# A change to a kernel

A Trainium2 kernel in raw Bass. Each change is traced through the code before it is run; then its result is given, and at the end why.

## The inputs

From the reference program:

~~~python
D_MODEL = 1024
BATCH = 1
SEQ = 128
DEPTH = 2
DEC_BATCH = 1
DEC_SEQ = 128
PAST_LEN = 128
GRID_W = 64
HEAD_DIM = 64
N_MOD = 6
RMS_EPS = 1e-6
N_ATTN_LAYERS = (DEPTH + 1) // 2
N_REC_LAYERS = DEPTH // 2
A_HEADS = D_MODEL // (2 * HEAD_DIM)
A_KV_HEADS = A_HEADS // 4
WINDOW = 128
ROPE_BASE = 10000.0
QBLK = 128
B_HEADS = D_MODEL // (2 * HEAD_DIM)
NA_ROWS = 8
NA_COLS = 16
C_DIM = D_MODEL // 2
C_SHORT = 3
C_EMB = 33
C_FFN = 64
HYENA_MIN_DECAY = math.log(1e-2) / 1.5
HYENA_MAX_DECAY = math.log(1e-2) / 0.3
D_KDIM = 128
D_VDIM = 128
D_HEADS = (D_MODEL // 2) // D_VDIM
D_CHUNK = 32
N_EXPERTS = 64
TOP_K = 8
D_EXPERT = 256
D_SHARED = 256
ROUTE_SCALE = 2.5
MOE_BLK = 128
A_Q = A_HEADS * HEAD_DIM
A_KV = A_KV_HEADS * HEAD_DIM
B_W = B_HEADS * HEAD_DIM
ATTN_SPLITS = (A_Q, A_KV, A_KV, B_W, B_W, B_W)
ATTN_IN = A_Q + 2 * A_KV + 3 * B_W
D_KTOT = D_HEADS * D_KDIM
D_VTOT = D_HEADS * D_VDIM
REC_SPLITS = (3 * C_DIM, D_KTOT, D_KTOT, D_KTOT, D_VTOT, D_VTOT)
~~~

The reference program's inputs, by name, type and shape:

~~~text
x_prompt: float32 [1, 128, 1024]
x_sample: float32 [1, 128, 1024]
cache_a_k: float32 [1, 1, 128, 2, 64]
cache_a_v: float32 [1, 1, 128, 2, 64]
cache_b_k: float32 [1, 1, 128, 8, 64]
cache_b_v: float32 [1, 1, 128, 8, 64]
state_d_fwd: float32 [1, 1, 4, 128, 128]
state_d_bwd: float32 [1, 1, 4, 128, 128]
c: float32 [1, 1024]
c_ctx: float32 [1024]
w_ada: float32 [2, 1024, 6144]
b_ada: float32 [2, 6144]
norm_mix: float32 [2, 1024]
norm_ffn: float32 [2, 1024]
w_in_attn: float32 [1, 1024, 2304]
w_out_attn: float32 [1, 1024, 1024]
sink_a: float32 [1, 8]
rpb_b: float32 [1, 8, 15, 31]
w_in_rec: float32 [1, 1024, 4096]
w_out_rec: float32 [1, 1024, 1024]
conv_w: float32 [1, 3, 1536]
conv_b: float32 [1, 1536]
filt_w1: float32 [1, 33, 64]
filt_b1: float32 [1, 64]
filt_w2: float32 [1, 64, 64]
filt_b2: float32 [1, 64]
filt_w3: float32 [1, 64, 64]
filt_b3: float32 [1, 64]
filt_freq: float32 [1, 64]
filt_w4: float32 [1, 64, 1024]
d_skip: float32 [1, 512]
lb_fwd: float32 [2, 512]
lb_bwd: float32 [2, 512]
norm_d: float32 [1, 128]
w_router: float32 [2, 1024, 64]
router_bias: float32 [2, 64]
w_gate: float32 [2, 64, 1024, 256]
w_up: float32 [2, 64, 1024, 256]
w_down: float32 [2, 64, 256, 1024]
ws_gate: float32 [2, 1024, 256]
ws_up: float32 [2, 1024, 256]
ws_down: float32 [2, 256, 1024]
final_norm: float32 [1024]
~~~

## The kernel

This version passes the check below. Parts that the changes do not touch are left out, as marked.

~~~python
from contextlib import ExitStack
import math
import numpy as np
import concourse.bass as bass
from concourse import mybir
F32 = mybir.dt.float32
BF16 = mybir.dt.bfloat16
I32 = mybir.dt.int32
U8 = mybir.dt.uint8
U32 = mybir.dt.uint32
ALU = mybir.AluOpType
ACT = mybir.ActivationFunctionType
AX = mybir.AxisListType.X
P = 128
D = 1024
KC = D // P
G = 2
NT = 4
# ... lines 19 to 22 left out
NE, FE = 64, 256
HD = 64
ATTN_IN, REC_IN = 2304, 4096
QA, KA, VA, QB, KB, VB = 0, 512, 640, 768, 1280, 1792
CQ, CF, CI, CG = 1536, 2048, 3072, 3584
GRID_W, NA_COLS = 64, 16
NHD = 4
LEVELS = [64, 32, 16, 8, 4, 2, 1]
MAGIC = 1.5 * 2.0 ** 23
TWO_PI = 2.0 * math.pi
# ... lines 33 to 44 stand in the diff
    out["ident"] = np.eye(P)
    out["dup"] = np.repeat(np.eye(P)[:, 0:2 * N_ADA], 2, axis=1)
    out["dup"] = np.concatenate([out["dup"], np.zeros((P, ROWS))], axis=1)
# ... lines 48 to 58 left out
        return np.concatenate(blocks, axis=1)
# ... lines 60 to 73 left out
    lo, hi = math.log(1e-2) / 1.5, math.log(1e-2) / 0.3
# ... lines 75 to 81 left out
    pos = np.stack([t // GRID_W, t % GRID_W], axis=1)
# ... lines 83 to 85 left out
    cs = np.clip(col - NA_COLS // 2, 0, GRID_W - NA_COLS)
    ok = (col[None, :] >= cs[:, None]) & (col[None, :] < cs[:, None] + NA_COLS)
    out["namask"] = np.where(ok, 0.0, -BIG)
    out["flip"] = (t[:, None] // GRID_W == t[None, :] // GRID_W) & (t[:, None] % GRID_W + t[None, :] % GRID_W == GRID_W - 1)
# ... lines 90 to 95 stand in the diff
        place[k] = (at, at + a.shape[1])
        at += a.shape[1]
    masks = [((t[:, None] // m) ^ 1) == (t[None, :] // m) for m in LEVELS] + [np.eye(P) > 0]
    return (place, np.concatenate(list(out.values()), axis=1).astype(np.float32),
            np.concatenate(masks, axis=1).astype(np.float32))
def trunk_kernel(nc, A, out, place):
    stages = []
# ... lines 103 to 121 left out
        return 2 if kind in ("mod", "in") else 1
# ... lines 123 to 125 left out
    for l in range(2):
        if l == 1:
            stages += [("hTmix1", 4)] + [(("gate", i, 1), 1) for i in range(8)]
            stages += [(("p1", i), 2) for i in range(4)] + [("hyena", 4), (("p1", 4), 2), ("hyenaI", 2), (("p1", 5), 2), (("p1", 6), 2)]
            for g in range(G):
                stages += [(f"glaT{g}", 3)] + [(("E", g, n), 1) for n in range(8)]
                stages += [(("p1", 7), 2)] if g == 0 else []
                for lev in range(8):
                    stages += [(("S", g, lev), 1)]
                    stages += [(("E", g, 8 + 2 * lev + n), 1) for n in range(2)] if lev < 4 else []
                stages += [(f"glaO{g}", 1)]
# ... lines 137 to 143 stand in the diff
        n_jobs += n
    AJ = {(kind, u): J[kind, u, 1] for kind, u in ATT}
# ... lines 146 to 149 left out
    with ctx:
        def sb(name, shape, dt=F32):
            return ctx.enter_context(nc.sbuf_tensor(name, shape, dt))
        def sem(name):
            return ctx.enter_context(nc.semaphore(name))
# ... lines 155 to 158 left out
        xn = sb("xn", [P, G, D])
# ... lines 160 to 164 left out
        wk = big[:, 20480:32768]
# ... lines 166 to 168 left out
        mod = sb("mod", [P, 2, 4, KC, G])
        gain = sb("gain", [P, 4, KC])
        wr = sb("wr", [P, KC, NE])
# ... lines 172 to 186 stand in the diff
        fsm = sb("fsm", [64, 4])
        nd = sb("nd", [P, P])
        gsave = sb("gsave", [P, 512])
        banks = [ctx.enter_context(nc.psum_tensor(f"bank{i}", [P, 512], F32)) for i in range(8)]
        def cs(name, a=0, n=None):
            lo, hi = place[name]
            return cst[:, lo + a:(lo + a + n if n is not None else hi)]
        ident = cs("ident")
# ... lines 195 to 209 left out
        PQA, PQB, SQA, SQR, SQB, PKB, SKB, CKB, PKA, SKA, CKA = 0, 4, 8, 12, 16, 20, 24, 28, 32, 33, 34
# ... lines 211 to 224 left out
        E = wk[:, 0:8192].rearrange("p (r h l t) -> p r h l t", r=2, h=NHD, l=8)
# ... lines 226 to 229 left out
        QK = hT[:, :, :].rearrange("p (b a h) t -> p b a (h t)", b=2, a=2)
        gu_slot = [big[:, k * 4096:(k + 1) * 4096].rearrange("p (a c f) -> p a c f", a=2, c=KC) for k in range(U)]
        d_slot = [big[:, 16384 + k * 2048:16384 + (k + 1) * 2048].rearrange("p (c n) -> p c n", c=2) for k in range(U)]
        xb = wk[:, 4096:7168].bitcast(BF16).rearrange("p (g a c t) -> p g a c t", g=G, a=3, c=KC)
        hg = wk[:, 7168:7168 + 2 * KC * P].rearrange("p (b c t) -> p b c t", b=2, c=KC)
        sgs = wk[:, 9216:9472]
# ... lines 236 to 246 stand in the diff
        sgd = wk[:, 10496:11008]
        fin = wk[:, 0:2048].rearrange("p (g n) -> p g n", g=G)
        fng = wk[:, 2048:3072]
        mm_done = sem("mm_done")
        ev_done = sem("ev_done")
# ... lines 252 to 265 left out
        gu_in = [[sem(f"gu_in{l}_{k}") for k in range(U)] for l in range(2)]
        d_in = [[sem(f"d_in{l}_{k}") for k in range(U)] for l in range(2)]
# ... lines 268 to 274 left out
        rot_ready, nab_ready = sem("rot_ready"), sem("nab_ready")
        negm_ready, exp_ready, o_ready = sem("negm_ready"), sem("exp_ready"), sem("o_ready")
# ... lines 277 to 289 stand in the diff
        shf_free, z_ready, y_spec_ready = sem("shf_free"), sem("z_ready"), sem("y_spec_ready")
        lbd_ready, lb_ready, fs_ready, f_ready, lf_ready = (
# ... lines 292 to 304 left out
        T = {k: n for n, k in enumerate(sequence)}
# ... lines 306 to 313 left out
                tile_job += [OJ[l][2 + i]]
        def slot(n):
# ... lines 316 to 322 stand in the diff
        YB = [(MB[l][2], MB[l][7]) for l in range(2)]
# ... lines 324 to 326 left out
        def fill(pe, j):
            if j >= 8:
                pe.wait_ge(ev_done, j - 7)
            return banks[j % 8]
        def take(eng, j):
            eng.wait_ge(mm_done, j + 1)
            if j:
                eng.wait_ge(ev_done, j)
            return banks[j % 8]
        def drained(eng, j):
            eng.wait_ge(ev_done, j + 1)
        def decayed(eng, lev, which, parts):
# ... lines 339 to 341 left out
            dst = QK[:, lev % 2, which, :].rearrange("p (h t) -> p h t", h=NHD)
            for src, r, k in parts:
                ins = eng.tensor_tensor(par(dst, k), par(glaT[:, src], k), par(E[:, r, :, lev - 1, :], k), ALU.mult)
# ... lines 345 to 347 left out
        def _(sp):
# ... lines 349 to 362 left out
            def load_gate_up(k, wg, wu, s):
                for i, w in enumerate((wg, wu)):
                    sp.dma_start(gu_slot[k][:, i], w.rearrange("(p c) f -> p c f", c=KC)).then_inc(s, 16)
            def load_down(k, wd, s):
                sp.dma_start(d_slot[k], wd.rearrange("(p c) n -> p c n", c=2)).then_inc(s, 16)
            def of(w, l, e):
                return A[w][l, bass.ds(e, 1)].rearrange("a k n -> (a k) n") if not isinstance(e, int) else A[w][l, e]
            for l in range(2):
                load_tiles(T["in", 1, 3] if l else 0, T["out", l, 1] + 1)
                sp.wait_ge(mm_done, tile_job[T["out", l, 1]] + 1)
                sp.wait_ge(xa_ready, 3 * (l + 1))
# ... lines 374 to 410 stand in the diff
        def _(pool):
            def row(src, n):
# ... lines 413 to 491 left out
        def _(pe):
# ... lines 493 to 751 left out
            def route(g, l):
# ... lines 753 to 759 left out
            def route_sums(l):
                for g in range(G):
                    drained(pe, J["route", g, l])
                    bk = fill(pe, J[f"rsum{l}"] + g)
                    pe.matmul(bk[:, 0:NE], lt[:, g, :], cs("pair"), start=True, stop=True).then_inc(mm_done, 1)
            def tokens(l):
                for g in range(G):
                    for half in range(2):
                        bk = fill(pe, J[f"tok{l}"] + 2 * g + half)
                        for i in range(4):
                            mm = pe.transpose(bk[:, i * P:(i + 1) * P], hT[:, 4 * half + i, g * P:(g + 1) * P], ident)
# ... lines 771 to 783 stand in the diff
                        w = w2[:, c, :].rearrange("p (j f) -> p f j", f=2)[:, f, :]
                        mm = pe.matmul(bk[:, f * 256:(f + 1) * 256], w, hT[:, c, :], start=(c == 0), stop=(c == KC - 1))
# ... lines 786 to 794 left out
            def shared_gate_up(l):
# ... lines 796 to 810 stand in the diff
                        after(pe, oh_ready, base + p + 1)
                        after(pe, sl_ready, base + p - 1)
                    else:
                        after(pe, h_ready, base + p)
                    bk = (tb, gub)[half]
                    for i in range(4):
# ... lines 817 to 853 stand in the diff
                    for g in range(G):
                        for half in range(2):
                            for a in range(3):
# ... lines 857 to 886 stand in the diff
                    pe.wait_ge(acc_read, l + 1)
                    with pe.Fori(0, NE) as e:
                        pe.wait_ge(ov["in"], 48 * e + 48)
                        pe.wait_ge(ov["h"], e)
                        dense_half(gu_slot[0][:, 0], MB[l][0])
                        dense_half(gu_slot[0][:, 1], MB[l][1]).then_inc(ov["gu"], 1)
                        pe.wait_ge(ov["h"], e + 1)
                        pe.wait_ge(ov["add"], 4 * e)
                        dense_down(d_slot[0], ACC[l], ov["y"], True)
            for l in range(2):
# ... lines 897 to 911 left out
                turn_group(J[f"hB{l}"], xn, 1)
# ... lines 913 to 918 stand in the diff
        @block.scalar
        def _(act):
            steps = [0]
            def link(ins):
                steps[0] += 1
                ins.then_inc(act_step, 1)
                act.wait_ge(act_step, steps[0])
            def sumsq(n):
# ... lines 927 to 935 left out
                dst = fin[:, g, :] if n >= 8 else xn[:, g, :]
# ... lines 937 to 1033 left out
            def route(g, l):
                bk = take(act, J["route", g, l])
                act.activation(lt[:, g, :], bk[:, 0:P], ACT.Copy).then_inc(ev_done, 1)
            def route_sums(l):
                for g in range(G):
# ... lines 1039 to 1041 left out
                    act.activation(rt[:, g, 0, :], bk[:, 0:NE], ACT.Sigmoid).then_inc(ev_done, 1)
            def tokens(l):
                for n in range(4):
                    act.wait_ge(mm_done, J[f"tok{l}"] + n + 1)
                    bk = banks[(J[f"tok{l}"] + n) % 8]
                    act.activation(xb[:, n // 2, 0, 4 * (n % 2):4 * (n % 2) + 4, :].rearrange("p c t -> p (c t)"), bk[:, :],
                                   ACT.Copy).then_inc(split_ready, 1)
# ... lines 1049 to 1056 stand in the diff
                    after(act, hga_filled, base + p + 1)
                    act.activation(hg[:, b, 0:4, :], tb[:, :].rearrange("p (c t) -> p c t", c=4), ACT.Copy).then_inc(hga_ev, 1)
                def sig(p):
                    after(act, gu_done, base + p + 1)
                    act.activation(sgs, gub[:, 0:256], ACT.Sigmoid).then_inc(sg_ready, 1)
                def top_parts(p):
                    after(act, sl_ready, base + p + 1)
                    for half in range(2):
                        after(act, y_filled, 2 * (base + p) + half + 1)
                        act.activation(ysp[:, 0, half * 512:(half + 1) * 512], yb[half][:, :], ACT.Copy,
                                       scale=sl[:, 1:2]).then_inc(y1_ready, 1)
                    for half in range(2):
# ... lines 1069 to 1090 stand in the diff
                    with act.Fori(0, NE) as e:
                        act.wait_ge(ov["gu"], e + 1)
# ... lines 1093 to 1146 left out
        def _(dve):
            steps = [0]
            def link(ins):
                steps[0] += 1
                ins.then_inc(dve_step, 1)
                dve.wait_ge(dve_step, steps[0])
# ... lines 1153 to 1320 left out
            def add_out(l):
                drained(dve, J["gate", 7, l])
                for k, (half, g) in enumerate(OUT):
# ... lines 1324 to 1330 left out
                    ins = dve.tensor_tensor(x[:, g, c], x[:, g, c], tmp, ALU.add)
# ... lines 1332 to 1343 left out
            def top8(l):
                drained(dve, J[f"rsum{l}"] + 1)
                sc, bi, best = rt[:, :, 0, :], rt[:, :, 1, :], st[:, 16:32].rearrange("p (g n) -> p g n", g=G)
                link(dve.tensor_tensor(bi, sc, rbias[:, l, :].unsqueeze(1).to_broadcast([P, G, NE]), ALU.add))
                for g in range(G):
                    ins = dve.max(out=best[:, g, :], in_=bi[:, g, :])
                link(ins)
                for g in range(G):
                    ins = dve.match_replace(out=sel[:, g, :], in_to_replace=best[:, g, :], in_values=bi[:, g, :], imm_value=-BIG)
# ... lines 1353 to 1401 stand in the diff
                for n in range(4):
                    g, cc = n // 2, slice(4 * (n % 2), 4 * (n % 2) + 4)
                    part = [xb[:, g, a, cc, :].rearrange("p c t -> p (c t)") for a in range(3)]
                    rem = split[:, g, (n % 2) * 512:(n % 2) * 512 + 512]
                    dve.wait_ge(split_ready, 4 * l + n + 1)
                    bk = take(dve, J[f"tok{l}"] + n)
                    dve.tensor_tensor(rem, bk[:, :], part[0], ALU.subtract).then_inc(ev_done, 1)
# ... lines 1409 to 1414 stand in the diff
                dve.tensor_tensor(sgd, sgd, b0[:, :], ALU.mult).then_inc(step, 1)
# ... lines 1416 to 1426 stand in the diff
                def hidden(p):
                    after(dve, sg_ready, base + p + 1)
                    dve.tensor_tensor(sgs, sgs, gub[:, 0:256], ALU.mult).then_inc(hid_step, 1)
                    after(dve, hid_step, base + p + 1)
                    dve.tensor_tensor(hid.rearrange("p f j -> p j f"), sgs.rearrange("p (j f) -> p j f", f=2),
                                      gub[:, 256:512].rearrange("p (j f) -> p j f", f=2), ALU.mult).then_inc(h_ready, 1)
                def turned(p):
# ... lines 1434 to 1441 stand in the diff
                def low_parts(p):
                    for half in range(2):
                        h = slice(half * 512, (half + 1) * 512)
                        after(dve, y1_ready, 2 * (base + p) + half + 1)
                        dve.scalar_tensor_tensor(out=rem[:, h], in0=yb[half][:, :], scalar=sl[:, 1:2], in1=ysp[:, 0, h],
                                                 op0=ALU.mult, op1=ALU.subtract).then_inc(r_ready, 1)
                    dve.tensor_scalar(back[:, :], cs("slot"), sl[:, 0:1], None, ALU.is_equal)
                    for half in range(2):
                        h = slice(half * 512, (half + 1) * 512)
# ... lines 1451 to 1482 stand in the diff
                        tmp = xn[:, g, h]
                        ins = dve.tensor_tensor(tmp, acc[2 * g + half][:, :], gates[:, g, 1, h], ALU.mult)
                        if g == G - 1 and half:
                            ins.then_inc(acc_read, 1)
# ... lines 1487 to 1492 left out
            def overflow(l):
                ov = OV[l]
# ... lines 1495 to 1520 stand in the diff
                            g, half = i // 2, i % 2
                            h = slice(half * 512, (half + 1) * 512)
                            tmp = xn[:, 0, 512:1024]
                            dve.wait_ge(ov["y"], 4 * e + i + 1)
                            dve.scalar_tensor_tensor(out=tmp, in0=ACC[l][i][:, :], scalar=rest[:, g, bass.ds(e, 1)],
                                                     in1=gates[:, g, 1, h], op0=ALU.mult, op1=ALU.mult).then_inc(ov["add"], 1)
                            dve.wait_ge(ov["add"], 4 * e + i + 1)
                            dve.tensor_tensor(x[:, g, h], x[:, g, h], tmp, ALU.add).then_inc(ov["step"], 1)
# ... lines 1529 to 1646 left out
            for l in range(2):
# ... lines 1648 to 1651 left out
                else:
# ... lines 1653 to 1661 left out
                    gla(0)
# ... lines 1663 to 1670 stand in the diff
_INS = ['x_prompt', 'x_sample', 'cache_a_k', 'cache_a_v', 'cache_b_k', 'cache_b_v', 'state_d_fwd', 'state_d_bwd', 'c',
# ... lines 1672 to 1696 left out
~~~

## The check

Each version is built for the chip and then run in the instruction-level simulator with its race detector on. The run must end, and the outputs must be finite and agree with the reference within bounds. A version can fail by a data race, a semaphore race, a deadlock, NaN or inf, wrong values, a read of memory that it has not written, or a refusal by the build. The simulator fills memory that was never written with NaN and refuses most reads of bytes that still belong to an earlier tile.

## Change 1, to the kernel above

~~~diff
--- before.py
+++ after.py
@@ -33,12 +33,22 @@
 PI_1, PI_2 = 6.28125, 0.0019350051879882812
 PI_3 = TWO_PI - PI_1 - PI_2
 BIG = 1e30
-CAP = 64
-NX = 2
-NU_E = NE + NX
-NP = NU_E // 2
 U = 4
-V = U // 2
+STATIC, DOUBLE, QUAD = 2, 2, 12
+CAP = {"T": 64, "D": 128, "Q": 32}
+def plan():
+    rank = {"T": [0], "D": [STATIC], "Q": [NE - QUAD]}
+    n_of = {"T": 2, "D": 1, "Q": 4}
+    steps, n = [], 1
+    for i, kind in enumerate("TQ" + "T" * 10 + "DQ" + "T" * 14 + "DQ"):
+        r = rank[kind][0]
+        steps += [(kind, r, n_of[kind], n)]
+        rank[kind][0] = r + n_of[kind] if i else STATIC + DOUBLE
+        n += n_of[kind]
+    return steps
+STEPS = plan()
+NS = len(STEPS)
+OWNER = [None] + [s for s, (_, _, m, _) in enumerate(STEPS) for _ in range(m)]
 def constants():
     t = np.arange(P)
     out = {}
@@ -90,6 +100,8 @@
     out["ones"] = np.ones((P, P))
     out["slot"] = np.broadcast_to(np.arange(1, 2 * P + 1), (P, 2 * P))
     out["spread"] = np.repeat((t % ROWS)[:, None] == np.arange(G)[None, :], P, axis=1)
+    caps = np.array([1024 + 64, 512 + 64] + [128] * DOUBLE + [64] * (NE - QUAD - STATIC - DOUBLE) + [32] * QUAD)
+    out["caps"] = np.broadcast_to(caps, (P, NE))
     out["tok"] = np.stack([t + 1, t + P + 1], axis=1)
     place, at = {}, 0
     for k, a in out.items():
@@ -137,7 +149,7 @@
                 if g == 0:
                     stages += [("tailE", 2), ("tailS", 2)]
         stages += [(f"oT{l}", 4), (f"outA{l}", 3), (f"hA{l}", 2), (f"outB{l}", 1)]
-        stages += [(("route", 0, l), 1), (f"hB{l}", 2), (("route", 1, l), 1), (f"rsum{l}", 2), (f"tok{l}", 4), (f"pos{l}", 1)]
+        stages += [(("route", 0, l), 1), (f"hB{l}", 2), (("route", 1, l), 1), (f"rsum{l}", 2), (f"tok{l}", 4)]
     J, n_jobs = {}, 0
     for name, n in stages:
         J[name] = n_jobs
@@ -172,15 +184,11 @@
         rbias = sb("rbias", [P, 2, NE])
         rt = sb("rt", [P, G, 2, NE])
         sel = sb("sel", [P, G, NE])
-        s1 = sb("s1", [P, G, NU_E])
-        gx = sb("gx", [P, G, NU_E])
-        rkg = sb("rkg", [P, G, NU_E, 4], BF16)
-        cnt = sb("cnt", [P, NE])
-        top = sb("top", [P, 8])
-        onehot = sb("onehot", [P, 2, G, 2, CAP], BF16)
+        sg = sb("sg", [P, G, 2, NE])
+        rkg = sb("rkg", [P, G, NE, 4], BF16)
+        onehot = sb("onehot", [P, 2, G, P], BF16)
         back = sb("back", [P, G * P], BF16)
         sl = sb("sl", [P, 2])
-        eint = sb("eint", [P, NX], I32)
         flagi = sb("flagi", [P, 1], I32)
         st = sb("st", [P, 32])
         sink = sb("sink", [P, 8])
@@ -236,11 +244,16 @@
         hid = wk[:, 9472:9728].rearrange("p (f j) -> p f j", f=2)
         hsT = wk[:, 9728:9984].rearrange("p (f t) -> p f t", f=2)
         ysp = wk[:, 9984:11520].bitcast(BF16).rearrange("p (a n) -> p a n", a=3)
-        key = wk[:, 11520:11712]
-        pick = wk[:, 11712:12096].rearrange("p (r k e) -> p r k e", r=NX, k=3)
-        pe1 = wk[:, 12096:12224].rearrange("p (r e) -> p r e", r=NX)
+        key = wk[:, 11520:11648].rearrange("p (a e) -> p a e", a=2)
+        rest_of = wk[:, 11648:11776].rearrange("p (a e) -> p a e", a=2)
+        ranked = wk[:, 11776:11840]
+        perm = wk[:, 11840:11904]
+        srt = wk[:, 11904:12160].rearrange("p (g a e) -> p g a e", g=G, a=2)
+        eint = wk[:, 12160:12224].bitcast(I32)
+        count = wk[:, 12224:12288]
+        sT = wk[:, 7424:7680].rearrange("p (g t) -> p g t", g=G)
         split = xn
-        prod = xn[:, 1, 0:2 * NX * NE].rearrange("p (r g e) -> p r g e", r=NX, g=G)
+        left = xn[:, 1, 0:G * NE].rearrange("p (g e) -> p g e", g=G)
         rem = xn[:, 0, :]
         lt = wk[:, 7168:7168 + G * P].rearrange("p (g t) -> p g t", g=G)
         hbd = wk[:, 9984:10496]
@@ -277,13 +290,15 @@
         split_ready, tok_ready, mask_ready = sem("split_ready"), sem("tok_ready"), sem("mask_ready")
         sh_gu, sh_sg, sh_h, sh_y = (sem(f"sh_{k}") for k in ("gu", "sg", "h", "y"))
         oh_ready, rk_ready = sem("oh_ready"), sem("rk_ready")
+        pos_done, key_ready, turned_done, sT_ready = sem("pos_done"), sem("key_ready"), sem("turned_done"), sem("sT_ready")
+        perm_ready, srt_done, id_ready = sem("perm_ready"), sem("srt_done"), sem("id_ready")
         hga_filled, hga_ev, hgb_filled, hgb_ev = sem("hga_filled"), sem("hga_ev"), sem("hgb_filled"), sem("hgb_ev")
         gu_done, sg_ready, hid_step, h_ready = sem("gu_done"), sem("sg_ready"), sem("hid_step"), sem("h_ready")
         t_done, hsT_ready, sl_ready = sem("t_done"), sem("hsT_ready"), sem("sl_ready")
         y_filled = sem("y_filled")
         y1_ready, r_ready, y2_ready, ysp_ready = sem("y1_ready"), sem("r_ready"), sem("y2_ready"), sem("ysp_ready")
         c_done, acc_read = sem("c_done"), sem("acc_read")
-        flag_ready, res_ready, sh_step = sem("flag_ready"), sem("res_ready"), sem("sh_step")
+        flag_ready, sh_step = sem("flag_ready"), sem("sh_step")
         OV = [{k: sem(f"over{l}_{k}") for k in ("in", "gu", "sg", "step", "h", "y", "add")} for l in range(2)]
         farg_ready = sem("farg_ready")
         hf_ready = sem("hf_ready")
@@ -316,7 +331,7 @@
             return wring[:, n % 3, :].rearrange("p (c n) -> p c n", c=KC)[:, :, 0:order[n].shape[2]]
         def tile_ready(eng, n):
             eng.wait_ge(wt_in[n % 3], 16 * (n // 3 + 1))
-        MB = [[banks[(J[f"pos{l}"] + 1 + i) % 8] for i in range(8)] for l in range(2)]
+        MB = [[banks[(J[f"tok{l}"] + 4 + i) % 8] for i in range(8)] for l in range(2)]
         ACC = [MB[l][3:7] for l in range(2)]
         GUB = [MB[l][0] for l in range(2)]
         TB = [MB[l][1] for l in range(2)]
@@ -374,37 +389,36 @@
                 sp.wait_ge(kv_out, 64)
                 load_gate_up(0, A["ws_gate"][l], A["ws_up"][l], gu_in[l][0])
                 load_down(0, A["ws_down"][l], d_in[l][0])
-                for e in (1, 2, 3, 0):
-                    if e == 0:
-                        sp.wait_ge(sh_gu, l + 1)
-                    load_gate_up(e, of("w_gate", l, e), of("w_up", l, e), gu_in[l][e])
-                    if e == 0:
-                        sp.wait_ge(sh_y, l + 1)
-                    load_down(e, of("w_down", l, e), d_in[l][e])
-                def load_pair(p, j, ids):
-                    sp.wait_ge(gu_done, l * NP + p - 1)
-                    for q in range(2):
-                        load_gate_up(2 * j + q, of("w_gate", l, ids[q]), of("w_up", l, ids[q]), gu_in[l][2 * j + q])
-                    sp.wait_ge(y_filled, 2 * (l * NP + p - 1))
-                    for q in range(2):
-                        load_down(2 * j + q, of("w_down", l, ids[q]), d_in[l][2 * j + q])
-                with sp.Fori(1, NE // U) as i:
-                    for j in range(V):
-                        load_pair(V * i + j, j, [U * i + 2 * j, U * i + 2 * j + 1])
-                sp.wait_ge(res_ready, l + 1)
-                load_pair(NP - 1, 0, [sp.value_load(eint[0:1, r:r + 1], min_val=0, max_val=NE - 1) for r in range(NX)])
+                for s, (kind, r0, m, n0) in enumerate(STEPS):
+                    if s == 1:
+                        sp.wait_ge(id_ready, l + 1)
+                    ids = [r if r < STATIC else sp.value_load(eint[0:1, r:r + 1], min_val=0, max_val=NE - 1) for r in range(r0, r0 + m)]
+                    for q in range(m):
+                        n = n0 + q
+                        if n == U:
+                            sp.wait_ge(sh_gu, l + 1)
+                        elif n > U:
+                            sp.wait_ge(gu_done, l * NS + OWNER[n - U] + 1)
+                        load_gate_up(n % U, of("w_gate", l, ids[q]), of("w_up", l, ids[q]), gu_in[l][n % U])
+                    for q in range(m):
+                        n = n0 + q
+                        if n == U:
+                            sp.wait_ge(sh_y, l + 1)
+                        elif n > U:
+                            sp.wait_ge(y_filled, 2 * (l * NS + OWNER[n - U] + 1))
+                        load_down(n % U, of("w_down", l, ids[q]), d_in[l][n % U])
                 sp.wait_ge(flag_ready, l + 1)
                 ov = OV[l]
                 with sp.If(sp.value_load(flagi[0:1, 0:1], min_val=0, max_val=1) > 0):
-                    sp.wait_ge(gu_done, (l + 1) * NP)
-                    sp.wait_ge(y_filled, 2 * (l + 1) * NP)
+                    sp.wait_ge(gu_done, (l + 1) * NS)
+                    sp.wait_ge(y_filled, 2 * (l + 1) * NS)
                     with sp.Fori(0, NE) as e:
                         sp.wait_ge(ov["y"], 4 * e)
                         load_gate_up(0, of("w_gate", l, e), of("w_up", l, e), ov["in"])
                         load_down(0, of("w_down", l, e), ov["in"])
                     sp.wait_ge(ov["y"], 4 * NE)
                 if l == 0:
-                    sp.wait_ge(gu_done, (l + 1) * NP)
+                    sp.wait_ge(gu_done, (l + 1) * NS)
                     load_tiles(T["in", 1, 0], T["in", 1, 3], early=range(T["in", 1, 0]))
                     sp.wait_ge(x_ready, 1)
         @block.gpsimd
@@ -771,13 +785,27 @@
                         mm.then_inc(mm_done, 1)
             def positions(l):
                 pe.wait_ge(mask_ready, l + 1)
-                bk = fill(pe, J[f"pos{l}"])
+                bk = GUB[l]
                 before, ones = cs("tail", P, P), cs("ones")
                 pe.matmul(bk[:, 0:NE], before, sel[:, 0, :], start=True, stop=True)
                 pe.matmul(bk[:, NE:2 * NE], ones, sel[:, 0, :], start=True, stop=False)
                 pe.matmul(bk[:, NE:2 * NE], before, sel[:, 1, :], start=False, stop=True)
                 pe.matmul(bk[:, 2 * NE:3 * NE], ones, sel[:, 0, :], start=True, stop=False)
-                pe.matmul(bk[:, 2 * NE:3 * NE], ones, sel[:, 1, :], start=False, stop=True).then_inc(mm_done, 1)
+                pe.matmul(bk[:, 2 * NE:3 * NE], ones, sel[:, 1, :], start=False, stop=True).then_inc(pos_done, 1)
+            def key_columns(l):
+                pe.wait_ge(key_ready, l + 1)
+                pe.transpose(GUB[l][:, 256:384], key.rearrange("p a e -> p (a e)"), ident)
+                for g in range(G):
+                    mm = pe.transpose(ACC[l][0][:, g * P:(g + 1) * P], sg[:, g].rearrange("p a e -> p (a e)"), ident)
+                mm.then_inc(turned_done, 1)
+            def into_ranks(l):
+                pe.wait_ge(sT_ready, l + 1)
+                pe.wait_ge(perm_ready, l + 1)
+                for g in range(G):
+                    for a in range(2):
+                        h = slice(NE * a, NE * (a + 1))
+                        mm = pe.matmul(GUB[l][:, (2 * g + a) * NE:(2 * g + a + 1) * NE], sT[h, g, :], perm[h, :], start=True, stop=True)
+                mm.then_inc(srt_done, 1)
             def dense_half(w2, bk):
                 for f in range(2):
                     for c in range(KC):
@@ -796,15 +824,16 @@
                 drained(pe, J[f"rsum{l}"] + 1)
                 pe.wait_ge(gu_in[l][0], 32)
                 dense_half(gu_slot[0][:, 0], MB[l][1])
-                positions(l)
+                key_columns(l)
                 dense_half(gu_slot[0][:, 1], MB[l][2]).then_inc(sh_gu, 1)
+                into_ranks(l)
             def shared_down(l):
                 pe.wait_ge(sh_h, l + 1)
                 pe.wait_ge(d_in[l][0], 16)
-                pe.wait_ge(ev_done, J[f"pos{l}"] + 1)
+                drained(pe, J[f"tok{l}"] + 3)
                 dense_down(d_slot[0], ACC[l], sh_y, False)
             def experts(l):
-                base = l * NP
+                base = l * NS
                 gub, tb, yb, acc = GUB[l], TB[l], YB[l], ACC[l]
                 def gather(p, b, half):
                     if half == 0:
@@ -817,37 +846,41 @@
                         c = 4 * half + i
                         for n in range(2 * 3):
                             mm = pe.matmul(bk[:, i * P:(i + 1) * P], xb[:, n // 3, n % 3, c, :],
-                                           onehot[:, b, n // 3].rearrange("p q s -> p (q s)"), start=(n == 0), stop=(n == 5))
+                                           onehot[:, b, n // 3, :], start=(n == 0), stop=(n == 5))
                     mm.then_inc((hga_filled, hgb_filled)[half], 1)
-                def gate_up(p, j, it):
+                def parts(m):
+                    return [slice(P // m * q, P // m * (q + 1)) for q in range(m)]
+                def gate_up(p, b):
+                    kind, r0, m, n0 = STEPS[p]
                     after(pe, hga_ev, base + p + 1)
                     after(pe, hgb_ev, base + p + 1)
-                    for q in range(2):
-                        pe.wait_ge(gu_in[l][2 * j + q], 32 * it + 32 * (2 if j == 0 and q == 0 else 1))
+                    for q in range(m):
+                        pe.wait_ge(gu_in[l][(n0 + q) % U], 32 * ((n0 + q) // U + 1))
                     for c in range(KC):
-                        for q in range(2):
-                            mm = pe.matmul(gub[CAP * q:CAP * (q + 1), :], hg[:, j, c, CAP * q:CAP * (q + 1)],
-                                           gu_slot[2 * j + q][:, :, c, :], start=(c == 0), stop=(c == KC - 1))
+                        for q, r in enumerate(parts(m)):
+                            mm = pe.matmul(gub[r, :], hg[:, b, c, r], gu_slot[(n0 + q) % U][:, :, c, :], start=(c == 0), stop=(c == KC - 1))
                     mm.then_inc(gu_done, 1)
-                def turn(p, e, j, last):
+                def turn(p, b, last):
+                    kind, r0, m, n0 = STEPS[p]
                     after(pe, h_ready, base + p + 1)
                     if not last:
                         after(pe, hga_ev, base + p + 2)
                     for f in range(2):
                         pe.transpose(tb[:, f * P:(f + 1) * P], hid[:, f, :], ident)
                     for g in range(G):
-                        mm = pe.matmul(tb[:, 256:264], onehot[:, j, g].rearrange("p q s -> p (q s)"),
-                                       rkg[:, g, bass.ds(e, 2), :].rearrange("p a n -> p (a n)"), start=(g == 0), stop=(g == 1))
+                        mm = pe.matmul(tb[:, 256:256 + 4 * m], onehot[:, b, g, :],
+                                       rkg[:, g, r0:r0 + m, :].rearrange("p a n -> p (a n)"), start=(g == 0), stop=(g == 1))
                     mm.then_inc(t_done, 1)
-                def down(p, j, it):
+                def down(p):
+                    kind, r0, m, n0 = STEPS[p]
                     after(pe, hsT_ready, base + p + 1)
-                    for q in range(2):
-                        pe.wait_ge(d_in[l][2 * j + q], 16 * it + 16 * (2 if j == 0 and q == 0 else 1))
+                    for q in range(m):
+                        pe.wait_ge(d_in[l][(n0 + q) % U], 16 * ((n0 + q) // U + 1))
                     for half in range(2):
                         for f in range(2):
-                            for q in range(2):
-                                mm = pe.matmul(yb[half][CAP * q:CAP * (q + 1), :], hsT[:, f, CAP * q:CAP * (q + 1)],
-                                               d_slot[2 * j + q][:, f, half * 512:(half + 1) * 512], start=(f == 0), stop=(f == 1))
+                            for q, r in enumerate(parts(m)):
+                                mm = pe.matmul(yb[half][r, :], hsT[:, f, r], d_slot[(n0 + q) % U][:, f, half * 512:(half + 1) * 512],
+                                               start=(f == 0), stop=(f == 1))
                         mm.then_inc(y_filled, 1)
                 def combine(p, last):
                     after(pe, ysp_ready, base + p + 1)
@@ -857,30 +890,25 @@
                                 mm = pe.matmul(acc[2 * g + half][:, :], back[:, g * P:(g + 1) * P],
                                                ysp[:, a, half * 512:(half + 1) * 512], start=False, stop=(last and a == 2))
                     mm.then_inc(c_done, 1)
-                def step(p, j, it, first=False, last=False):
-                    gate_up(p, j, it)
+                def step(p):
+                    b, last = p % 2, p == NS - 1
+                    gate_up(p, b)
                     if not last:
-                        gather(p + 1, 1 - j, 0)
-                    if not first:
+                        gather(p + 1, 1 - b, 0)
+                    if p:
                         combine(p - 1, False)
-                    if first:
+                    else:
                         pe.wait_ge(rk_ready, l + 1)
-                    turn(p, 2 * p, j, last)
+                    turn(p, b, last)
                     if not last:
-                        gather(p + 1, 1 - j, 1)
-                    down(p, j, it)
+                        gather(p + 1, 1 - b, 1)
+                    down(p)
                 pe.wait_ge(tok_ready, 4 * l + 4)
                 gather(0, 0, 0)
                 gather(0, 0, 1)
-                step(0, 0, 0, first=True)
-                step(1, 1, 0)
-                with pe.Fori(1, NP // V - 1) as i:
-                    for j in range(V):
-                        step(V * i + j, j, i)
-                step(NP - 3, 0, NP // V - 1)
-                step(NP - 2, 1, NP // V - 1)
-                step(NP - 1, 0, NP // V, last=True)
-                combine(NP - 1, True)
+                for p in range(NS):
+                    step(p)
+                combine(NS - 1, True)
                 pe.wait_ge(flag_ready, l + 1)
                 ov = OV[l]
                 with pe.If(pe.value_load(flagi[0:1, 0:1], min_val=0, max_val=1) > 0):
@@ -913,6 +941,7 @@
                 route(1, l)
                 route_sums(l)
                 tokens(l)
+                positions(l)
                 shared_gate_up(l)
                 shared_down(l)
                 experts(l)
@@ -1049,8 +1078,10 @@
             def dense_sigmoid(s, bk):
                 act.activation(sgd, bk[:, :], ACT.Sigmoid).then_inc(s, 1)
             def experts(l):
-                base = l * NP
+                base = l * NS
                 gub, tb, yb = GUB[l], TB[l], YB[l]
+                act.wait_ge(turned_done, l + 1)
+                act.activation(sT.rearrange("p g t -> p (g t)"), ACC[l][0][:, 0:256], ACT.Copy).then_inc(sT_ready, 1)
                 act.wait_ge(sh_gu, l + 1)
                 dense_sigmoid(sh_sg, MB[l][1])
                 def half_a(p, b):
@@ -1069,22 +1100,14 @@
                         after(act, r_ready, 2 * (base + p) + half + 1)
                         act.activation(ysp[:, 1, half * 512:(half + 1) * 512], rem[:, half * 512:(half + 1) * 512],
                                        ACT.Copy).then_inc(y2_ready, 1)
-                def step(p, j, first=False, last=False):
-                    if not first:
+                half_a(0, 0)
+                for p in range(NS):
+                    if p:
                         top_parts(p - 1)
                     sig(p)
-                    if not last:
-                        half_a(p + 1, 1 - j)
-                half_a(0, 0)
-                step(0, 0, first=True)
-                step(1, 1)
-                with act.Fori(1, NP // V - 1) as i:
-                    for j in range(V):
-                        step(V * i + j, j)
-                step(NP - 3, 0)
-                step(NP - 2, 1)
-                step(NP - 1, 0, last=True)
-                top_parts(NP - 1)
+                    if p < NS - 1:
+                        half_a(p + 1, 1 - p % 2)
+                top_parts(NS - 1)
                 act.wait_ge(flag_ready, l + 1)
                 ov = OV[l]
                 with act.If(act.value_load(flagi[0:1, 0:1], min_val=0, max_val=1) > 0):
@@ -1353,49 +1376,53 @@
                 link(ins)
                 dve.tensor_tensor(sel[:, :, :], sel[:, :, :], bi, ALU.not_equal).then_inc(mask_ready, 1)
                 dve.wait_ge(mask_ready, l + 1)
-                g0 = gx[:, :, 0:NE]
+                g0 = sg[:, :, 1, :]
                 link(dve.tensor_tensor(g0, sel[:, :, :], sc, ALU.mult))
                 link(dve.tensor_reduce(st[:, 6:8], g0, AX, ALU.add))
                 link(dve.reciprocal(st[:, 12:14], st[:, 6:8]))
                 for g in range(G):
-                    ins = dve.tensor_scalar(gx[:, g, 0:NE], gx[:, g, 0:NE], st[:, 12 + g:13 + g], 2.5, ALU.mult, ALU.mult)
+                    ins = dve.tensor_scalar(sg[:, g, 1, :], sg[:, g, 1, :], st[:, 12 + g:13 + g], 2.5, ALU.mult, ALU.mult)
                 link(ins)
             def positions(l):
-                bk = take(dve, J[f"pos{l}"])
-                link(dve.scalar_tensor_tensor(out=s1[:, :, 0:NE], in0=bk[:, 0:2 * NE].rearrange("p (g e) -> p g e", g=G), scalar=1.0,
-                                              in1=sel[:, :, :], op0=ALU.add, op1=ALU.mult))
-                dve.tensor_copy(cnt[:, :], bk[:, 2 * NE:3 * NE]).then_inc(ev_done, 1)
-                drained(dve, J[f"pos{l}"])
-            def spare_units(l):
-                k64 = cs("slot", 63, 3 * NE)[:, 0:2 * NE + 1:NE]
-                k3 = key.rearrange("p (k e) -> p k e", k=3)
-                link(dve.tensor_tensor(k3, cnt[:, :].unsqueeze(1).to_broadcast([P, 3, NE]), k64.unsqueeze(2).to_broadcast([P, 3, NE]),
-                                       ALU.is_gt))
-                link(dve.scalar_tensor_tensor(out=key, in0=key, scalar=1001.0, in1=cs("slot", 0, 3 * NE), op0=ALU.mult, op1=ALU.subtract))
-                link(dve.max(out=top[:, :], in_=key))
-                dve.tensor_scalar(flagi[:, :], top[:, NX:NX + 1], 0.0, None, ALU.is_gt).then_inc(flag_ready, 1)
-                link(dve.tensor_tensor(pick, k3.unsqueeze(1).to_broadcast([P, NX, 3, NE]),
-                                       top[:, 0:NX].unsqueeze(2).unsqueeze(2).to_broadcast([P, NX, 3, NE]), ALU.is_equal))
-                link(dve.tensor_reduce(pe1, pick.rearrange("p r k e -> p r e k"), AX, ALU.add))
-                shift = st[:, 16:16 + 3 * NX].rearrange("p (r k) -> p r k", r=NX)
-                link(dve.tensor_reduce(shift, pick, AX, ALU.add))
-                link(dve.tensor_tensor(shift, shift, k64.unsqueeze(1).to_broadcast([P, NX, 3]), ALU.mult))
-                link(dve.tensor_reduce(st[:, 24:24 + NX], shift, AX, ALU.add))
-                each = pe1.unsqueeze(2).to_broadcast([P, NX, G, NE])
-                for src, dst in ((s1, st[:, 16:16 + 2 * NX]), (gx, st[:, 20:20 + 2 * NX])):
-                    link(dve.tensor_tensor(prod, src[:, :, 0:NE].unsqueeze(1).to_broadcast([P, NX, G, NE]), each, ALU.mult))
-                    link(dve.tensor_reduce(dst.rearrange("p (r g) -> p r g", r=NX), prod, AX, ALU.add))
-                for g in range(G):
-                    link(dve.tensor_tensor(s1[:, g, NE:NU_E], st[:, 16 + g:16 + 2 * NX:G], st[:, 24:24 + NX], ALU.subtract))
-                    link(dve.tensor_copy(gx[:, g, NE:NU_E], st[:, 20 + g:20 + 2 * NX:G]))
-                link(dve.tensor_tensor(prod[:, :, 0, :], pe1, cs("slot", 0, NE).unsqueeze(1).to_broadcast([P, NX, NE]), ALU.mult))
-                link(dve.tensor_reduce(st[:, 28:28 + NX], prod[:, :, 0, :], AX, ALU.add))
-                dve.tensor_scalar(eint[:, :], st[:, 28:28 + NX], 1.0, None, ALU.subtract).then_inc(res_ready, 1)
+                bk = GUB[l]
+                dve.wait_ge(pos_done, l + 1)
+                dve.scalar_tensor_tensor(out=sg[:, :, 0, :], in0=bk[:, 0:2 * NE].rearrange("p (g e) -> p g e", g=G), scalar=1.0,
+                                         in1=sel[:, :, :], op0=ALU.add, op1=ALU.mult)
+                link(dve.scalar_tensor_tensor(out=key, in0=bk[:, 2 * NE:3 * NE].unsqueeze(1).to_broadcast([P, 2, NE]), scalar=float(NE),
+                                              in1=cs("slot", 0, NE).unsqueeze(1).to_broadcast([P, 2, NE]), op0=ALU.mult, op1=ALU.subtract))
+                dve.tensor_scalar(key[:, :, 0:1], key[:, :, 0:1], 1024.0 * NE, None, ALU.add)
+                dve.tensor_scalar(key[:, :, 1:2], key[:, :, 1:2], 512.0 * NE, None, ALU.add).then_inc(key_ready, 1)
+                dve.wait_ge(key_ready, l + 1)
+            def rank_experts(l):
+                left_in = key[:, 0, :]
+                for r in range(NE // 8):
+                    best = ranked[:, 8 * r:8 * r + 8]
+                    link(dve.max(out=best, in_=left_in))
+                    if r < NE // 8 - 1:
+                        link(dve.match_replace(out=rest_of[:, r % 2, :], in_to_replace=best, in_values=left_in, imm_value=-BIG))
+                        left_in = rest_of[:, r % 2, :]
+                tmp = rest_of[:, 0, :]
+                link(dve.tensor_scalar(count, ranked, 1.0 / NE, 32.5 / NE, ALU.mult, ALU.add))
+                link(dve.tensor_scalar(count, count, MAGIC, None, ALU.add))
+                link(dve.tensor_scalar(count, count, MAGIC, None, ALU.subtract))
+                link(dve.scalar_tensor_tensor(out=tmp, in0=count, scalar=float(NE), in1=ranked, op0=ALU.mult, op1=ALU.subtract))
+                dve.tensor_scalar(eint, tmp, 1.0, None, ALU.subtract).then_inc(id_ready, 1)
+            def rank_columns(l):
+                dve.wait_ge(turned_done, l + 1)
+                dve.tensor_scalar(perm, ranked, GUB[l][:, 256:257], None, ALU.is_equal).then_inc(perm_ready, 1)
+            def rows_in_ranks(l):
+                dve.wait_ge(srt_done, l + 1)
+                link(dve.tensor_copy(srt.rearrange("p g a e -> p (g a e)"), GUB[l][:, 0:256]))
+            def check_counts(l):
+                over = rest_of[:, 1, :]
+                link(dve.tensor_tensor(over, count, cs("caps"), ALU.is_gt))
+                link(dve.max(out=st[:, 16:24], in_=over))
+                dve.tensor_scalar(flagi[:, :], st[:, 16:17], 0.0, None, ALU.is_gt).then_inc(flag_ready, 1)
             def row_values(l):
-                link(dve.tensor_copy(rkg[:, :, :, 0], cs("tok").unsqueeze(2).to_broadcast([P, G, NU_E])))
-                left = prod.rearrange("p r g e -> p (r g e)")[:, 0:G * NU_E].rearrange("p (g e) -> p g e", g=G)
-                link(dve.tensor_copy(rkg[:, :, :, 1], gx[:, :, :]))
-                link(dve.tensor_tensor(left, gx[:, :, :], rkg[:, :, :, 1], ALU.subtract))
+                gate = srt[:, :, 1, :]
+                link(dve.tensor_copy(rkg[:, :, :, 0], cs("tok").unsqueeze(2).to_broadcast([P, G, NE])))
+                link(dve.tensor_copy(rkg[:, :, :, 1], gate))
+                link(dve.tensor_tensor(left, gate, rkg[:, :, :, 1], ALU.subtract))
                 link(dve.tensor_copy(rkg[:, :, :, 2], left))
                 dve.tensor_tensor(rkg[:, :, :, 3], left, rkg[:, :, :, 2], ALU.subtract).then_inc(rk_ready, 1)
             def tokens(l):
@@ -1409,6 +1436,8 @@
                     drained(dve, J[f"tok{l}"] + n)
                     link(dve.tensor_copy(part[1], rem))
                     dve.tensor_tensor(part[2], rem, part[1], ALU.subtract).then_inc(tok_ready, 1)
+                    if n == 1:
+                        rank_columns(l)
                 dve.wait_ge(tok_ready, 4 * l + 4)
             def dense_hidden(sg, n_sg, step, n_step, done, b0, b1):
                 dve.wait_ge(sg, n_sg)
@@ -1416,11 +1445,14 @@
                 dve.wait_ge(step, n_step)
                 dve.tensor_tensor(hbd, sgd, b1[:, :], ALU.mult).then_inc(done, 1)
             def experts(l):
-                base = l * NP
+                base = l * NS
                 gub, tb, yb, acc = GUB[l], TB[l], YB[l], ACC[l]
-                def columns(p, e, b):
-                    dve.tensor_tensor(onehot[:, b], cs("slot", 0, CAP).unsqueeze(1).unsqueeze(1).to_broadcast([P, G, 2, CAP]),
-                                      s1[:, :, bass.ds(e, 2)].unsqueeze(3).to_broadcast([P, G, 2, CAP]), ALU.is_equal).then_inc(oh_ready, 1)
+                def columns(p):
+                    kind, r0, m, n0 = STEPS[p]
+                    w = [P, G, m, CAP[kind]]
+                    dve.tensor_tensor(onehot[:, p % 2].rearrange("p g (q s) -> p g q s", q=m),
+                                      cs("slot", 0, CAP[kind]).unsqueeze(1).unsqueeze(1).to_broadcast(w),
+                                      srt[:, :, 0, r0:r0 + m].unsqueeze(3).to_broadcast(w), ALU.is_equal).then_inc(oh_ready, 1)
                 def half_b(p, b):
                     after(dve, hgb_filled, base + p + 1)
                     dve.tensor_copy(hg[:, b, 4:8, :], gub[:, :].rearrange("p (c t) -> p c t", c=4)).then_inc(hgb_ev, 1)
@@ -1434,8 +1466,9 @@
                     after(dve, t_done, base + p + 1)
                     dve.tensor_copy(hsT, tb[:, 0:256].rearrange("p (f t) -> p f t", f=2)).then_inc(hsT_ready, 1)
                     dve.tensor_copy(sl[:, 0:1], tb[:, 256:257])
-                    for q in range(2):
-                        r = slice(CAP * q, CAP * (q + 1))
+                    m = STEPS[p][2]
+                    for q in range(m):
+                        r = slice(P // m * q, P // m * (q + 1))
                         a = 256 + 4 * q
                         ins = dve.tensor_scalar(sl[r, 1:2], tb[r, a + 1:a + 2], tb[r, a + 2:a + 3], tb[r, a + 3:a + 4], ALU.add, ALU.add)
                     ins.then_inc(sl_ready, 1)
@@ -1451,32 +1484,27 @@
                         after(dve, y2_ready, 2 * (base + p) + half + 1)
                         ins = dve.tensor_tensor(ysp[:, 2, h], rem[:, h], ysp[:, 1, h], ALU.subtract)
                     ins.then_inc(ysp_ready, 1)
-                def step(p, j, first=False, ahead=True, last=False):
-                    if not first:
+                def step(p):
+                    if p:
                         low_parts(p - 1)
                     hidden(p)
                     turned(p)
-                    if ahead:
-                        columns(p + 2, 2 * p + 4, j)
-                    if not last:
-                        half_b(p + 1, 1 - j)
-                columns(0, 0, 0)
-                columns(1, 2, 1)
+                    if p + 2 < NS:
+                        columns(p + 2)
+                    if p + 1 < NS:
+                        half_b(p + 1, 1 - p % 2)
                 dense_hidden(sh_sg, l + 1, sh_step, l + 1, sh_h, MB[l][1], MB[l][2])
+                rows_in_ranks(l)
+                columns(0)
+                columns(1)
                 half_b(0, 0)
                 dve.wait_ge(sh_y, l + 1)
-                spare_units(l)
                 row_values(l)
-                step(0, 0, first=True)
-                step(1, 1)
-                with dve.Fori(1, NP // V - 1) as i:
-                    for j in range(V):
-                        step(V * i + j, j)
-                step(NP - 3, 0)
-                step(NP - 2, 1, ahead=False)
-                step(NP - 1, 0, ahead=False, last=True)
-                low_parts(NP - 1)
-                dve.wait_ge(c_done, (l + 1) * NP)
+                check_counts(l)
+                for p in range(NS):
+                    step(p)
+                low_parts(NS - 1)
+                dve.wait_ge(c_done, (l + 1) * NS)
                 for g in range(G):
                     for half in range(2):
                         h = slice(half * 512, (half + 1) * 512)
@@ -1495,26 +1523,19 @@
                 dve.wait_ge(flag_ready, l + 1)
                 with dve.If(dve.value_load(flagi[0:1, 0:1], min_val=0, max_val=1) > 0):
                     rest = xn[:, 0, 0:G * NE].rearrange("p (g e) -> p g e", g=G)
-                    part = xn[:, 0, 128:128 + G * NE].rearrange("p (g e) -> p g e", g=G)
-                    dve.scalar_tensor_tensor(out=rest, in0=s1[:, :, 0:NE], scalar=float(CAP), in1=gx[:, :, 0:NE],
-                                             op0=ALU.is_gt, op1=ALU.mult).then_inc(ov["step"], 1)
-                    dve.wait_ge(ov["step"], 1)
-                    n = 1
-                    for r in range(NX):
-                        for k in range(3):
-                            seen = pick[:, r, k, :].unsqueeze(1).to_broadcast([P, G, NE])
-                            for lo in (float(CAP * (k + 1)), float(CAP * (k + 2))):
-                                dve.scalar_tensor_tensor(out=part, in0=s1[:, :, 0:NE], scalar=lo, in1=seen,
-                                                         op0=ALU.is_gt, op1=ALU.mult).then_inc(ov["step"], 1)
-                                n += 1
-                                dve.wait_ge(ov["step"], n)
-                                dve.tensor_tensor(part, part, gx[:, :, 0:NE], ALU.mult).then_inc(ov["step"], 1)
-                                n += 1
-                                dve.wait_ge(ov["step"], n)
-                                op = ALU.subtract if lo == CAP * (k + 1) else ALU.add
-                                dve.tensor_tensor(rest, rest, part, op).then_inc(ov["step"], 1)
-                                n += 1
-                                dve.wait_ge(ov["step"], n)
+                    cap, more = xn[:, 0, 128:192], xn[:, 0, 192:256]
+                    n = 0
+                    def then(ins):
+                        nonlocal n
+                        n += 1
+                        ins.then_inc(ov["step"], 1)
+                        dve.wait_ge(ov["step"], n)
+                    then(dve.tensor_scalar(cap, key[:, 0, :], ranked[:, NE - QUAD - 1:NE - QUAD], 32.0, ALU.is_ge, ALU.mult))
+                    for last, op in ((STATIC + DOUBLE - 1, ALU.add), (STATIC - 1, ALU.subtract)):
+                        then(dve.tensor_scalar(more, key[:, 0, :], ranked[:, last:last + 1], 64.0, ALU.is_ge, ALU.mult))
+                        then(dve.tensor_tensor(cap, cap, more, op))
+                    then(dve.tensor_tensor(rest, sg[:, :, 0, :], cap.unsqueeze(1).to_broadcast([P, G, NE]), ALU.subtract))
+                    then(dve.scalar_tensor_tensor(out=rest, in0=rest, scalar=32.0, in1=sg[:, :, 1, :], op0=ALU.is_gt, op1=ALU.mult))
                     with dve.Fori(0, NE) as e:
                         dense_hidden(ov["sg"], e + 1, ov["step"], 5 * e + n + 1, ov["h"], MB[l][0], MB[l][1])
                         for i in range(4):
@@ -1663,8 +1684,9 @@
                     gla(1)
                 add_out(l)
                 top8(l)
+                positions(l)
+                rank_experts(l)
                 tokens(l)
-                positions(l)
                 experts(l)
             norm(8)
             norm(9)
~~~

### Trace

1. Hunks in order.
- Constants: `CAP` becomes a dict; `plan()`, `STEPS`, `NS`, `OWNER` appear.
- `caps` joins the constant table; stage `pos{l}` goes.
- SBUF: `s1, gx, cnt, top, eint` go; `sg`, new `onehot` and `rkg` shapes.
- `wk` views: `key, rest_of, ranked, perm, srt, eint, count, sT`; `left` in `xn`.
- Seven semaphores in, `res_ready` out; `MB` starts at `J[tok]+4`.
- SP: expert loads by rank, unrolled.
- PE: `positions` into GUB, `key_columns`, `into_ranks`, unrolled steps.
- ACT: `sT` copy, unrolled steps.
- DVE: ranking, `columns`, `turned`, overflow caps, call order.

2. Plan. The string has 2+10+2+14+2 = 30 steps: 25 T, 2 D, 3 Q, so 50+2+12 = 64 units. The first T takes ranks 0–1 and then sets T to 4; the other 24 T take 4–51. D takes 2 and 3; Q takes 52–63. Units run 1 to 64 and `OWNER` has 65 entries. `caps` has 2+2+48+12 = 64 columns. All agree.

3. Space. Removed: `s1` 528, `gx` 528, `cnt` 256, `top` 32, `eint` 8, `rkg` 32 bytes = 1384. Added: `sg` 1024, `caps` 256. Memory shrinks. In `wk`, `key` begins at 11520 where `ysp` ends, and `count` ends at 12288, the width of `wk`. `d_slot[2..3]` covers only `wk[0:4096]`.

4. Banks. Tok jobs J..J+3 lie in MB[4..7]; MB[0] is bank J+4, last used by job J-4. Is it free for `positions`? `mask_ready` comes after `drained(dve, J[f"rsum{l}"] + 1)`, which is job J-1. It is free. MB[1], MB[2] and ACC[0]=MB[3] held J-3, J-2 and J-1, covered by `drained(pe, J[f"rsum{l}"] + 1)`. ACC[1..3] held tok data; `drained(pe, J[f"tok{l}"] + 3)` precedes `dense_down`.

5. GUB reuse. PE writes 0:192 and raises `pos_done`; DVE reads it twice, the second read linked, before `key_ready`; PE then writes 256:384. DVE reads column 256 after `turned_done` and raises `perm_ready`; only then does `into_ranks` write 0:256. DVE copies that after `srt_done`, linked, before `columns(0)` raises `oh_ready`, which the gather awaits. No DVE read overlaps a PE write here.

6. `into_ranks` uses `sT[h, g, :]` with h = 0:64 and 64:128, so two row tiles write one bank. The Trainium skill's PSUM page says different row tiles must not write one bank at once, and its TensorE page that matmuls with small K may run side by side on the array. Nothing separates a=0 from a=1 except the PE queue. The four outputs use disjoint columns and each is a single start-and-stop group, so in program order the values are right. Whether the check models concurrency inside one engine's queue cannot be seen in the printed code. This stays open as the main exposure.

7. Ranking arithmetic. `key` = 64·count − (e+1), plus 65536 for e=0 and 32768 for e=1. Counts are at most 256, so 16384 < 32768: ranks 0 and 1 are experts 0 and 1, as the static load assumes. Keys are unique. `rest_of` alternates: r=0 reads key and writes 0; r=1 reads 0 and writes 1; r=6 writes 0; r=7 reads 0. `count` is c + (31.5−e)/64, within ±0.493 of an integer, so MAGIC rounds it to c. Then 64c − ranked − 1 = e, an exact integer for the int32 write. Experts 0 and 1 keep offsets 1024 and 512 in `count`, matching `caps`.

8. Permutation. Both halves of `key` carry the same 64 keys, so the transpose puts key e on partitions e and 64+e. `perm` compares each with `ranked`. `sg` transposed has positions on 0:64 and gates on 64:128, so the products give position and gate by rank. The scalar `GUB[l][:, 256:257]` is a PSUM pointer scalar beside an SBUF tensor. `sT` does not touch `lt` (7168:7424). The later `hg` write over `sT` follows a gather issued after `into_ranks`, and the skill's TensorE page states that matmuls complete in program order.

9. Load counts. Unit n uses slot n%4. Step 0: n=1,2, waits of 32 for gates and 16 for downs. Step 1 (Q): n=3,4,5,6; n=4 waits for `sh_gu`, n=5 and 6 for `gu_done` ≥ 30l+1. PE awaits 32·(4//4+1)=64 on slot 0, the shared load plus this one. Last step: n=61..64; unit 64 in slot 0 is awaited at 32·17=544, and SP first awaits unit 60's owner. `n-U` always belongs to an earlier step, so no load waits for its own step. No slot has two unit loads in flight.

10. Deadlock. DVE in `tokens` at n==1 waits for `turned_done`. PE reaches it after tok transposes, positions and the shared gate load, none needing tok2 or tok3 evictions. ACT copies `sT` after its token loop. `into_ranks` then has both semaphores, and `shared_down` awaits `sh_h`, which DVE raises before `rows_in_ranks`. SP step 1 awaits `id_ready`, raised before DVE's tokens. `columns` runs 30 times per layer and `combine` 30 times; the bases are 30l.

11. Shapes. `onehot` splits 128 into 2×64, 1×128 or 4×32, equal to CAP. For Q, `gub[r, :]` starts at 0, 32, 64, 96 with 32 columns; `start=True` clears only its own quadrant, so the four interleaved groups are independent. `tb[:, 256:272]` holds Q's values. Tokens up to 256 fit bf16.

12. Overflow. Cap is 32 for key ≥ ranked[51], plus 64 for ranks 0–3, minus 64 for ranks 0–1; the test adds 32. That gives 64, 128, 64, 32 as planned. n = 1+4+2 = 7 feeds `5 * e + n + 1`.

13. Left open: SP now issues 62 `value_load`s per layer for the expert ids, and how the builder handles their registers is not shown. `key` is also written earlier, before SP's `kv_out` wait is implied; the earlier users of `wk[11520:]` are in lines left out.

14. The counts, banks and arithmetic close. The riskiest new access is `into_ranks` on GUB, closed for the other engines by `perm_ready`, `sT_ready` and `srt_done`, and within PE only by queue order. The forecast is a pass, with a PSUM conflict there or a build refusal over registers as the alternatives.

Verdict before the run: it passes the check (chance of passing: 68 in 100).

### Result

The version failed with a data race.

~~~text
PsumBankConflict: PSUM bank conflict (core 0): PE WRITE(bank3) and the earlier PE WRITE(bank3) both use PSUM bank 3, partitions 0-31, and nothing orders them: the earlier instruction is PE instruction #716 and engine PE is only synchronized with PE instructions through #699. PSUM collision: two Tensor Engine matmuls from different row tiles (stationary operands at SBUF partitions 0 and 64, tiling mode 64x128) write the same PSUM bank quadrant (partitions 0-127 and 0-127) without ordering. The PE array runs different row tiles of one tiling mode concurrently; on trn2 this is NRT error 1004 (PSUM_COLLISION) at 4 or more fp32 columns per matmul and silently wrong sums at 1-2 columns.
Prior Instruction I-3762 :  PE Matmult wait:S[perm_ready]>=1 out=[dt.float32@bank3_set:[[512, 128], [1, 64]]] in=[dt.float32@big_set+32320:[[32768, 64], [1, 64]], dt.float32@big_set+27904:[[32768, 64], [1, 128]]] start_tensor_calc=True stop_tensor_calc=True tile_size=(64, 128) tile_position=(0, 0) 
Current Instruction I-3763 :  PE Matmult out=[dt.float32@bank3_set+64:[[512, 128], [1, 64]]] in=[dt.float32@big_set+2129472:[[32768, 64], [1, 64]], dt.float32@big_set+2125056:[[32768, 64], [1, 128]]] start_tensor_calc=True stop_tensor_calc=True tile_size=(64, 128) tile_position=(64, 0) 
~~~

## Trying a fix

Step 6 found it: PE instruction I-3762 is the `a=0` matmul at `tile_position=(0, 0)`, I-3763 the `a=1` one at `(64, 0)`; both write `bank3`, which is `GUB[l]`. A completion wait between the halves must order them; it needs no other bank.

~~~diff
--- before.py
+++ after.py
@@ -802,9 +802,10 @@
                 pe.wait_ge(sT_ready, l + 1)
                 pe.wait_ge(perm_ready, l + 1)
-                for g in range(G):
-                    for a in range(2):
-                        h = slice(NE * a, NE * (a + 1))
+                for a in range(2):
+                    h = slice(NE * a, NE * (a + 1))
+                    for g in range(G):
                         mm = pe.matmul(GUB[l][:, (2 * g + a) * NE:(2 * g + a + 1) * NE], sT[h, g, :], perm[h, :], start=True, stop=True)
-                mm.then_inc(srt_done, 1)
+                    mm.then_inc(srt_done, 1)
+                    pe.wait_ge(srt_done, 2 * l + a + 1)
             def dense_half(w2, bk):
                 for f in range(2):
@@ -1412,5 +1413,5 @@
                 dve.tensor_scalar(perm, ranked, GUB[l][:, 256:257], None, ALU.is_equal).then_inc(perm_ready, 1)
             def rows_in_ranks(l):
-                dve.wait_ge(srt_done, l + 1)
+                dve.wait_ge(srt_done, 2 * l + 2)
                 link(dve.tensor_copy(srt.rearrange("p g a e -> p (g a e)"), GUB[l][:, 0:256]))
             def check_counts(l):
~~~

Each half's two matmuls share a row tile, and the wait on `srt_done` holds the second half until the first has completed. The count rises by two per layer, so DVE waits for 2 and then 4. No bank, memory or semaphore is added, and PE waits only on its own earlier matmuls, so no deadlock follows. What remains is a second fault behind this one: SP's many `value_load` registers, or the left-out users of `wk`. Chance of passing: 82 in 100.

The patched version passed the check.

The pass confirms that the wait between the `a=0` and `a=1` halves orders the two row tiles; the patched version was not run on a chip. It cures the fault and keeps the whole change. It gives up the overlap of the two halves. The wait after `a=1` orders more than the fault needs, since DVE waits for the full count itself. No run tested the patch without it.

## Why change 1 failed

The rule stands in the message and on the Trainium skill's PSUM page: different row tiles of one tiling mode run concurrently, and their writes to one bank × quadrant have to be ordered. Disjoint columns do not help.

The page measures error 1004 from 4 fp32 columns per matmul, and these have 64, so a chip would be harmed too (this kernel on a chip: not run). Before the change, the matmuls in the printed parts contract over all 128 partitions, so no second row tile arises there.

The trace in hindsight. Step 6 named the exact pair and cited the rule, but then argued that "in program order the values are right" and left the matter to what the check models. The page it cited already answers: it measures this collision, as an error, at 4 or more columns, and `NE` is 64. The slice `h` and the absence of a wait between the matmuls of the two halves were printed.

Step 14 then called it closed "within PE only by queue order", which is not enough for different row tiles. In-order completion, cited in step 8 for the `hg` overwrite, does not keep two tiles from writing at the same time. It does make one increment on the last matmul of a half cover that half, which is what the patched version waits for.

Step 13's register worry over 62 `value_load`s per layer was no fault: the patched version keeps them, built and passed. The counts in steps 2, 7 and 9 hold.

To carry over. When a change slices matmul operands at partitions such as 0 and 64, check whether the resulting row tiles of one tiling mode write one PSUM bank and quadrant; PE queue order and disjoint columns do not separate them.
